# A change to a kernel

A Trainium2 kernel in raw Bass. Each change is traced through the code before it is run; then its result is given, and at the end why.

## The inputs

From the reference program:

~~~python
D_MODEL = 1024
BATCH = 1
SEQ = 256
DEPTH = 1
ATTN_HEADS = 8
HEAD_DIM = D_MODEL // 16
ATTN_WIDTH = ATTN_HEADS * HEAD_DIM
ROPE_DIM = HEAD_DIM // 4
ROPE_THETA = 500000.0
MOBA_BLOCK = 256
MOBA_TOP_K = 3
QUERY_CHUNK = 64
POOL_WINDOWS = (2, 4, 8, 16)
POOL_GROUPS = len(POOL_WINDOWS)
POOL_WIDTH = D_MODEL // 2
POOL_GROUP_DIM = POOL_WIDTH // POOL_GROUPS
N_BRANCHES = 2
IN_WIDTH = 3 * ATTN_WIDTH + POOL_WIDTH + N_BRANCHES * D_MODEL
D_FF = 2816
CONV_WIDTH = 3
EPS = 1e-6
NEG_INF = -1e30
DEPTH_2 = 2
MLA_HEADS = 8
MLA_NOPE = 64
MLA_ROPE = 32
MLA_V = 64
Q_LORA = 384
KV_LORA = 256
ROPE_BASE = 10000.0
DSA_HEADS = 8
DSA_DIM = 64
IDX_HEADS = 8
IDX_DIM = 32
TOPK_MAX = 256
D_MIX = MLA_HEADS * MLA_V + DSA_HEADS * DSA_DIM
N_EXPERTS = 16
N_GROUPS = 4
EXPERTS_PER_GROUP = N_EXPERTS // N_GROUPS
TOP_K_EXPERTS = 2
GROUP_SCORE_K = 2
D_FF_EXPERT = 512
ALPHA = (2.0 * DEPTH_2) ** 0.25
BETA = (8.0 * DEPTH_2) ** -0.25
Q_BLOCK = 128
LN_EPS = 1e-5
RMS_EPS = 1e-6
def setup_inputs(seed=0):
    out = dict(first_inputs(seed))
    for name, value in second_inputs(seed + 1).items():
        if name != "x":
            out[name + "_2"] = value
    return out
def setup_inputs(seed=0):
    import zlib
    import numpy as np
    out = dict(_drawn_inputs(seed))
    spreads = {}
    factors = {'norm_mix_g': 3.395,
     'q_norm_g': 8.0,
     'k_norm_g': 8.0,
     'norm_ffn_g': 2.992,
     'conv_b': 3.099,
     'q_norm_g_2': 8.0,
     'kv_norm_g_2': 8.0,
     'router_bias_2': 4.12}
    for name, (base, spread) in spreads.items():
        noise = np.random.default_rng([zlib.crc32(name.encode()), seed]).standard_normal(out[name].shape)
        drawn = base * np.exp(spread * noise) if base else spread * noise
        out[name] = __import__('jax').numpy.asarray(drawn.astype(out[name].dtype))
    for name, factor in factors.items():
        out[name] = (out[name] * factor).astype(out[name].dtype)
    return out
~~~

## The kernel

This version passes the check below. Parts that the changes do not touch are left out, as marked.

~~~python
from contextlib import ExitStack
import numpy as np
import concourse.bass as bass
from concourse import mybir
F32 = mybir.dt.float32
F32R = mybir.dt.float32r
BF16 = mybir.dt.bfloat16
ACT = mybir.ActivationFunctionType
ALU = mybir.AluOpType
AX = mybir.AxisListType
P = 128
SEQ, D = 256, 1024
HALVES = SEQ // P
DC = D // P
# ... lines 15 to 26 left out
QC, KVC = Q_LORA // P, KV_LORA // P
ROPE2 = KR // 2
MLA_D = HD + KR
IDX_HEADS, IDX_D = 8, 32
# ... lines 31 to 40 left out
EXPERTS, EGROUPS, EPG, TOP_E = 16, 4, 4, 2
SLOTS = 64
# ... lines 43 to 49 left out
N_FIRST, N_GAINS, N_CONV, N_TABLES, N_ROUTER = 7, 2, 2, 3, 2
TAKEN = -3e38
X_CHUNKS = "p (q c) -> p c q"
RING = 3
SLAB = 2048
# ... lines 55 to 76 left out
C_SIN2 = C_COS2 + HALVES * ROPE2
C_TRI = C_SIN2 + HALVES * ROPE2
C_BEFORE = C_TRI + EPG * EPG
C_ONE = C_BEFORE + P
# ... lines 81 to 87 stand in the diff
V_BG = V_G1 + DC
V_G2 = V_BG + 2 * DC
V_PS = V_G2 + DC
V_QA = V_PS + GROUPS
V_KVA = V_QA + LAYERS * QC
V_N = V_KVA + LAYERS * KVC
SEMAPHORES = """x_in first_in gains_in conv_in tables_in router_in ln_in out_stored
# ... lines 95 to 101 left out
 gated ab_summed half_out left_out heads_turned heads_high heads_low x_updated
 scores logits bias_ready probs flipped probs_turned weighted sums_inverted heads_saved
 acc_closed tap2 tap1 taps_g taps_v silu_done act_ready act_hi act_lo
 in_saved0 in_saved1 qup_saved0 qup_saved1 kv_saved0 kv_saved1 pads_zero
# ... lines 106 to 112 stand in the diff
MOE_COUNTS |= {f"moe_{name}": EXPERTS for name in """silu_done act_gated turned turned_copied map_ready out_high out_ready scattered""".split()}
SEMAPHORES += list(MOE_COUNTS)
SEMAPHORES += """late_own late_in late_hot late_gathered late_xg late_raised late_silu late_gated
 late_turned late_act late_map late_lowered late_high late_out""".split()
def constants():
    c = np.zeros((P, C_N), np.float32)
    c[:, C_ID:C_ID + P] = np.eye(P)
    t = np.arange(SEQ)
    for half in range(HALVES):
        q = half * P + np.arange(P)
        at = half * SEQ
        c[:, C_MASK + at:C_MASK + at + SEQ] = np.where(t[None, :] <= q[:, None], 0.0, NEG)
        c[:, C_DIST + at:C_DIST + at + SEQ] = t[None, :] - q[:, None]
        for g, w in enumerate(POOL_WINDOWS):
            s = q
            inside = (s[:, None] <= t[None, :]) & (s[:, None] > t[None, :] - w)
            band = inside / np.minimum(t + 1.0, w)[None, :] - (s[:, None] == t[None, :])
            at = C_BAND + (g * HALVES + half) * SEQ
            c[:, at:at + SEQ] = band
        for n, theta, ccos, csin in ((ROPE1, 500000.0, C_COS1, C_SIN1), (ROPE2, 10000.0, C_COS2, C_SIN2)):
            inv = (np.float32(theta) ** (-np.arange(n, dtype=np.float32) / np.float32(n))).astype(np.float32)
            ang = q.astype(np.float32)[:, None] * inv[None, :]
            c[:, ccos + half * n:ccos + (half + 1) * n] = np.cos(ang)
            c[:, csin + half * n:csin + (half + 1) * n] = np.sin(ang)
    for e in range(EPG):
        for j in range(e):
            c[:, C_TRI + e * EPG + j] = 1.0
    c[:, C_BEFORE:C_ONE] = np.arange(P)[:, None] < np.arange(P)[None, :]
# ... lines 141 to 148 stand in the diff
        self.eng, self.sems, self.count = eng, sems, {}
    def next(self, name, k=1):
        self.count[name] = self.count.get(name, 0) + k
        self.eng.wait_ge(self.sems[name], self.count[name])
    def skip(self, name, k=1):
        self.count[name] = self.count.get(name, 0) + k
# ... lines 155 to 157 left out
def build(nc, A, out):
    ctx = ExitStack()
    with ctx:
        def sb(name, shape, dt=F32):
            return ctx.enter_context(nc.sbuf_tensor(name, shape, dt))
        S = {name: ctx.enter_context(nc.semaphore(name)) for name in SEMAPHORES}
        bank = [ctx.enter_context(nc.psum_tensor(f"bank{i}", [P, 512], F32)) for i in range(8)]
        const = sb("const", [P, C_KEPT])
        vec = sb("vec", [P, V_N])
        conv = sb("conv", [P, TAPS + 1, 2 * FFC])
        router_w = sb("router_w", [P, DC, EXPERTS])
# ... lines 169 to 174 left out
        raw = sb("raw", [P, RING, SLAB])
# ... lines 176 to 178 left out
        with nc.sbuf_tensor("marks", [P, P + 2], BF16) as marks, \
                nc.sbuf_tensor("picked", [P, HALVES * EXPERTS], BF16) as picked:
            pass
        value = sb("value", [P, HALVES, WIDTH])
        with nc.sbuf_tensor("q_r", [P, SLAB], F32R) as q_r, nc.sbuf_tensor("k_r", [P, SLAB], F32R) as k_r:
# ... lines 184 to 186 left out
        one_hot = sb("one_hot", [P, 2, HALVES, EPG, SLOTS], F32R)
        slot_gate = sb("slot_gate", [P, 2])
        rounds = sb("rounds", [P, 1], mybir.dt.int32)
        with nc.sbuf_tensor("attention_slot", [P, SLAB], F32) as attention_slot:
            pass
        logit = sb("logit", [P, 2, SEQ])
# ... lines 193 to 201 left out
        route = sb("route", [P, 8, HALVES * EXPERTS])
        with nc.sbuf_tensor("hi", [P, RING, SLAB], F32R) as hi, \
                nc.sbuf_tensor("lo", [P, RING, SLAB], F32R) as lo, \
# ... lines 205 to 211 stand in the diff
        expert_out = sb("expert_out", [P, 2, 512], F32R)
        slot_to_token = sb("slot_to_token", [P, 2, SEQ], F32R)
        act_t = sb("act_t", [P, 2, FFE // P, SLOTS])
        hot_gate = sb("hot_gate", [P, 2, HALVES, P])
        ident = const[:, C_ID:C_ID + P]
        mask = const[:, C_MASK:C_DIST].rearrange("p (a t) -> p a t", a=HALVES)
        dist = const[:, C_DIST:C_COS1].rearrange("p (a t) -> p a t", a=HALVES)
        before, one = marks[:, 0:P], marks[:, P:P + 1]
        def table(at, n):
            return const[:, at:at + HALVES * n].rearrange("p (a n) -> p a n", a=HALVES)
        cos1, sin1 = table(C_COS1, ROPE1), table(C_SIN1, ROPE1)
        cos2, sin2 = table(C_COS2, ROPE2), table(C_SIN2, ROPE2)
        tri = const[:, C_TRI:C_BEFORE].rearrange("p (e j) -> p e j", e=EPG)
# ... lines 225 to 247 left out
        place = route[:, 3, :]
        def row_chunks(part, half, i):
            return x_rows[:, part, half, 512 * i:512 * (i + 1)].rearrange("p (c q) -> p c q", q=P)
        def x_chunks(half, i):
            return x[:, half, :].rearrange(X_CHUNKS, c=DC)[:, 4 * i:4 * i + 4, :]
        def act_out(t):
            return t.rearrange("s (c p) -> s p c", c=FFE // P)
        def by_slab(t):
# ... lines 256 to 263 stand in the diff
        gain_banks = [bank[0:2], [bank[3], bank[2]]]
        biased, rank = route[:, 3, :], route[:, 5, :]
        TIE = [P, HALVES * EGROUPS, EPG, EPG]
        def slab_of(tile, n, k):
            return lambda width: tile[:, n % RING, 0:k * width].rearrange("p (k n) -> p k n", k=k)
        moe_slots = [wide_b[:]] + [raw[:, i, :] for i in range(RING)]
        moe_slots += [moe_w[:, RING * part + i, :] for i in (2, 0, 1) for part in range(2)]
        moe_slots += [q_t[:].rearrange("p h t -> p (h t)"), k_t[:].rearrange("p h t -> p (h t)")]
        moe_slots += [xn[:].rearrange("p a n -> p (a n)"), flat[:, 2 * FFE:2 * FFE + SLAB], wide_a[:]]
        moe_slots += [attention_slot[:]]
        RAW_SLOT, RING_SLOT, XN_SLOT = 1, 1 + RING, 12
# ... lines 275 to 279 left out
        def high(n):
            return q_r[:] if apart_from_ring(n) else hi[:, n % RING, :]
        def low(n):
            return k_r[:] if apart_from_ring(n) else lo[:, n % RING, :]
# ... lines 284 to 289 left out
        def wait_raw(eng, n, j=None, per=0):
            eng.wait_ge(S[f"raw_in{n % RING}"], 16 * count(n // RING + 1, j, per // RING))
        def wait_slot(eng, name, n, j=None, per=0):
            if (j is not None or n >= RING) and not apart_from_ring(n):
                eng.wait_ge(S[name], count(n - RING + 1, j, per))
        def moe_wait(eng, layer, name, n):
            eng.wait_ge(S[name], layer * MOE_COUNTS[name] + n)
        def further_rounds(eng, layer):
            eng.wait_ge(S["rounds_known"], layer + 1)
# ... lines 299 to 331 left out
        def _(sp):
            def load(n, src, j=None, per=0):
                k, width = src.shape[1], src.shape[2]
                if j is not None or n >= RING:
                    sp.wait_ge(S["lo_done"], count(n - RING + 1, j, per))
                dst = raw[:, n % RING, 0:k * width].rearrange("p (k n) -> p k n", k=k)
                sp.dma_start(dst, src).then_inc(S[f"raw_in{n % RING}"], 16)
# ... lines 339 to 368 left out
            for layer in range(LAYERS):
# ... lines 370 to 385 left out
                def moe_load(m, src):
# ... lines 387 to 395 left out
                    elif m < MOE_SLOTS:
                        sp.wait_ge(S["router_logits"], layer + 1)
# ... lines 398 to 427 left out
        def _(pool):
# ... lines 429 to 432 left out
            nc.gpsimd.memset(one_hot[:].bitcast(F32), 0.0).then_inc(S["fills_set"], 1)
# ... lines 434 to 439 left out
            def rotate(x1, x2, tmp, shape):
# ... lines 441 to 444 left out
                nc.gpsimd.tensor_tensor(x1, tmp(0), tmp(1), ALU.subtract).then_inc(S["rope_summed"], 1)
# ... lines 446 to 452 left out
            pool.dma_start(router_w[:], A["router_w_2"].rearrange("(k p) e -> p k e", p=P)).then_inc(S["router_in"], 16)
            pool.dma_start(router_b[:], A["router_bias_2"].partition_broadcast(P)).then_inc(S["router_in"], 16)
# ... lines 455 to 457 left out
            for layer in range(LAYERS):
# ... lines 459 to 491 left out
                w.skip("rope_summed", 2)
                w.next("turned_a", 8)
                load_ln(A["ln1_g_2"][layer], A["ln1_b_2"][layer])
                for n in range(layer_base(layer) + L_O, layer_base(layer) + L_O + 4):
                    wait_slab(pool, "lo_done", n - 1)
                    wait_slab(pool, "hi_done", n)
                    for i in range(4):
                        part = slice(512 * i, 512 * (i + 1))
                        ins = nc.gpsimd.tensor_tensor(low(n)[:, part], raw[:, n % RING, part],
                                                      high(n)[:, part].bitcast(F32), ALU.subtract)
                    ins.then_inc(S["lo_done"], 1)
                pool.wait_ge(S["weighted"], 2 * HEADS * (2 * layer + 2))
                nc.gpsimd.tensor_copy(marks[:, 0:P + 1], const[:, C_BEFORE:C_ONE + 1]).then_inc(S["marks_made"], 1)
                for i in range(HALVES):
                    root(1, i)
                pool.wait_ge(S["ln_done"], 2 * HALVES * layer + HALVES)
                w.next("compared", 2)
                nc.gpsimd.tensor_tensor(route_pairs[1], route_pairs[1], tri.unsqueeze(1).broadcast_to(TIE), ALU.mult)\
# ... lines 510 to 515 stand in the diff
                for i in range(HALVES):
                    root(1, i)
        @block.scalar
        def _(act):
            w = Waits(act, S)
            split = [0]
            def split_hi(n, j=None, per=0, size=SLAB):
                wait_raw(act, n, j, per)
                wait_slot(act, "slab_used", n, j, per)
                nc.scalar.copy(high(n)[:, 0:size], raw[:, n % RING, 0:size]).then_inc(S["hi_done"], 1)
            def split_quarter(n, i):
# ... lines 527 to 529 left out
                part = slice(512 * i, 512 * (i + 1))
                ins = nc.scalar.copy(high(n)[:, part], raw[:, n % RING, part])
                if i == 3:
                    ins.then_inc(S["hi_done"], 1)
                    split[0] += 1
            def splits_to(n):
                while split[0] <= min(n, S_END - 1):
                    m = split[0]
                    short = (m - S_BLOCK2) % PER_LAYER if m >= S_BLOCK2 else -1
                    size = {L_IN_C: DC * (IN2 - D - 512), L_UK: 1024, L_UV: 1024}.get(short, SLAB)
                    size = 3 * 4 * MLA_D if short in (L_QUP, L_QUP + 1) else size
                    split_hi(m, size=size)
                    split[0] += 1
# ... lines 543 to 558 left out
            def table_params():
                act.dma_start(const[:, C_MASK:C_KEPT], A["constants"][:, C_MASK:C_KEPT]).then_inc(S["tables_in"], 16)
# ... lines 561 to 573 left out
            def feature_major(chunks, gain=None, low=False, to=xs):
                for b in range(0, chunks, 2):
                    k = min(2, chunks - b)
                    w.next("fm_turned")
                    src = fm_bank(fm[0], low)[:, 0:k * SEQ].rearrange("p (c t) -> p c t", c=k)
                    if gain is None:
                        nc.scalar.copy(to[:, b:b + k, 0:SEQ], src).then_inc(S["fm_hi"], 1)
                    else:
                        for c in range(k):
                            nc.scalar.activation(xs[:, b + c, 0:SEQ], src[:, c, :], ACT.Copy,
                                                 scale=vec[:, gain(b + c):gain(b + c) + 1]).then_inc(S["fm_hi"], 1)
                    fm[0] += 1
# ... lines 586 to 610 left out
            def save_half(n, name, saves):
                wait_slab(act, "slab_used", n)
                for dst, src in saves:
                    nc.scalar.copy(dst, src).then_inc(S[name], 1)
# ... lines 615 to 618 left out
            nc.scalar.copy(vec[:], bank[0][:, 0:V_N]).then_inc(S["params_copied"], 1)
# ... lines 620 to 668 left out
            for g in range(GROUPS):
                nc.scalar.activation(xs[:, 4 + g, 0:SEQ], bank[6 + g // 2][:, (g % 2) * SEQ:(g % 2 + 1) * SEQ],
                                     ACT.Copy, scale=vec[:, V_PS + g:V_PS + g + 1]).then_inc(S["mixed_hi"], 1)
# ... lines 672 to 677 left out
            for i in range(4):
                w.next("ab_summed")
                nc.scalar.copy(xs[:, 2 * i:2 * i + 2, 0:SEQ], mix[:, 2 * i:2 * i + 2, :]).then_inc(S["mixed_hi"], 1)
# ... lines 681 to 685 left out
            def ffn_step(n, par, j, jj=None):
# ... lines 687 to 689 left out
                for side in (0, 1):
# ... lines 691 to 695 left out
                    for c in range(2):
                        at = j * 2 + side * FFC + c
                        nc.scalar.activation(y[:, side, c, :], bank[side][:, c * SEQ:(c + 1) * SEQ], ACT.Identity,
                                             bias=conv[:, TAPS, bass.ds(at, 1)],
                                             scale=conv[:, 2, bass.ds(at, 1)]).then_inc(S["tap2"], 1)
# ... lines 701 to 703 left out
                nc.scalar.copy(act_s[:, par, :, 0:SEQ], y[:, 1, :, :]).then_inc(S["act_hi"], 1)
# ... lines 705 to 708 left out
            split[0] = S_BLOCK2
            splits_to(S_BLOCK2 + L_IN + 1)
            earlier = None
            for layer in range(LAYERS):
                b = layer_base(layer)
                feature_major(DC)
# ... lines 715 to 725 left out
                w.skip("in_saved0", 1)
                w.skip("in_saved1", 3)
                splits_to(b + L_QUP + 1)
                save_half(b + L_IN_B + 1, "in_saved0", [(proj[:, 0, D:D + 512], bank[4][:])])
                def turned_b(at):
                    act.wait_ge(S["turned_b"], 6 * layer + at + 1)
                    nc.scalar.copy(sparse_t[:, 2 * TURN_B[at]:2 * TURN_B[at] + 2, :],
                                   bank[6][:].rearrange("p (c t) -> p c t", c=2)).then_inc(S["copied_even"], 1)
                def idx_relu(i):
# ... lines 735 to 737 left out
                    nc.scalar.activation(logit[:, i % 2, 0:keys], bank[6 + i % 2][:, 0:keys], ACT.Relu,
                                         scale=IDX_D ** -0.5).then_inc(S["idx_relu"], 1)
# ... lines 740 to 743 left out
                feature_major(QC + KVC, lambda c: V_QA + QC * layer + c if c < QC else V_KVA + KVC * layer + c - QC,
# ... lines 745 to 761 left out
                for i in range(4):
                    w.next("turned_a")
                    nc.scalar.copy(q_t[:, 2 * i:2 * i + 2, :], bank[4 + 2 * (i % 2)][:].rearrange("p (c t) -> p c t", c=2))\
# ... lines 765 to 772 stand in the diff
                    nc.scalar.copy(dst, src).then_inc(S["heads_high"], 1)
                def heads_beside(i):
                    if i in (1, 2):
                        heads_high(i - 1)
# ... lines 777 to 782 left out
                def rows_high(half):
                    act.wait_ge(S["ln_done"], 2 * HALVES * layer + 1 + half)
                    for i in range(2):
                        nc.scalar.copy(row_chunks(0, half, i), x_chunks(half, i)).then_inc(S["rows_hi"], 1)
# ... lines 787 to 800 stand in the diff
                                   from_[:].rearrange("p (c e s) -> p e c s", c=2, e=EPG)).then_inc(S["moe_xg_ready"], 1)
                def silu(e):
                    moe_wait(act, layer, "moe_used", first_pair(e) + 4)
                    if e:
                        moe_wait(act, layer, "moe_act_gated", e)
                    nc.scalar.activation(silu_e, bank[e % 2][0:SLOTS, :], ACT.Silu).then_inc(S["moe_silu_done"], 1)
                def turned_copied(e):
                    moe_wait(act, layer, "moe_turned", e + 1)
                    nc.scalar.copy(act_t[:, e % 2], bank[3][:, 0:SEQ].rearrange("p (c s) -> p c s", s=SLOTS))\
                        .then_inc(S["moe_turned_copied"], 1)
                def out_copied(e):
# ... lines 812 to 815 left out
                    nc.scalar.activation(expert_out[:, 0, :], bank[2][:], ACT.Copy, scale=slot_gate[:, e % 2:e % 2 + 1])\
# ... lines 817 to 830 left out
                split[0] = b + PER_LAYER
                splits_to(b + PER_LAYER)
                out_copied(EXPERTS - 1)
                def late_expert(e, t):
                    act.wait_ge(S["late_gathered"], t + 1)
                    nc.scalar.copy(xg[:, 0, 0], bank[0][:].rearrange("p (c s) -> p c s", c=DC)).then_inc(S["late_xg"], 1)
# ... lines 837 to 839 left out
                    nc.scalar.copy(act_t[:, 0], bank[3][:, 0:SEQ].rearrange("p (c s) -> p c s", s=SLOTS))\
# ... lines 841 to 843 left out
                    nc.scalar.activation(expert_out[:, 0, :], bank[2][:], ACT.Copy, scale=slot_gate[:, 0:1])\
# ... lines 845 to 851 left out
        def _(dve):
            w = Waits(dve, S)
            split = [0]
            tt = nc.vector.tensor_tensor
            def split_lo(n, j=None, per=0, size=SLAB):
                wait_slab(dve, "hi_done", n, j, per)
                tt(low(n)[:, 0:size], raw[:, n % RING, 0:size], high(n)[:, 0:size].bitcast(F32),
                   ALU.subtract).then_inc(S["lo_done"], 1)
# ... lines 860 to 876 left out
            def feature_major(chunks, gain=None, low=False, to=xs):
                for b in range(0, chunks, 2):
                    k = min(2, chunks - b)
                    w.next("fm_hi", 1 if gain is None else k)
                    src = fm_bank(fm[0], low)[:, 0:k * SEQ].rearrange("p (c t) -> p c t", c=k)
                    if gain is None:
                        tt(to[:, b:b + k, SEQ:2 * SEQ], src, to[:, b:b + k, 0:SEQ].bitcast(F32), ALU.subtract)\
                            .then_inc(S["fm_lo"], 1)
                    else:
                        for c in range(k):
                            ins = nc.vector.scalar_tensor_tensor(
                                out=xs[:, b + c, SEQ:2 * SEQ], in0=src[:, c, :],
                                scalar=vec[:, gain(b + c):gain(b + c) + 1],
                                in1=xs[:, b + c, 0:SEQ].bitcast(F32), op0=ALU.mult, op1=ALU.subtract)
                        ins.then_inc(S["fm_lo"], 1)
                    fm[0] += 1
            def rotate(x1, x2, c, s, tmp, shape, step="rope"):
                c, s = (t.unsqueeze(2).broadcast_to(shape) for t in (c, s))
                for dst, a, t in ((0, x1, c), (1, x2, s), (2, x2, c), (3, x1, s)):
                    tt(tmp(dst), a, t, ALU.mult).then_inc(S["rope_products"], 1)
                w.next("rope_products", 4)
                tt(x1, tmp(0), tmp(1), ALU.subtract).then_inc(S["rope_summed"], 1)
                tt(x2, tmp(2), tmp(3), ALU.add).then_inc(S["rope_summed"], 1)
# ... lines 900 to 943 left out
            def router():
                def step(ins):
                    ins.then_inc(S["router_step"], 1)
# ... lines 947 to 952 left out
                dve.wait_ge(S["router_in"], 16 * N_ROUTER)
# ... lines 954 to 960 left out
                tt(route_pairs[1], other, own, ALU.is_equal).then_inc(S["compared"], 1)
                tt(route_pairs[0], other, own, ALU.is_gt).then_inc(S["compared"], 1)
                two = [P, n_groups, 2, 2]
                sums = route[:, 6:8, :].rearrange("p i n -> p (i n)")[:, 0:6 * n_groups].rearrange("p (g s) -> p g s", s=6)
                tt(sums[:, :, 0:4].rearrange("p g (i j) -> p g i j", i=2), v[:, :, 0:2].unsqueeze(3).broadcast_to(two),
                   v[:, :, 2:4].unsqueeze(2).broadcast_to(two), ALU.add).then_inc(S["router_step"], 1)
                tt(sums[:, :, 4:6], v[:, :, 0:EPG:2], v[:, :, 1:EPG:2], ALU.add).then_inc(S["router_step"], 1)
# ... lines 968 to 985 left out
                nc.vector.scalar_tensor_tensor(out=by_group(picked[:]), in0=by_group(rank), scalar=TOP_E - 0.5,
                                               in1=is_top.unsqueeze(2).broadcast_to([P, n_groups, EPG]),
                                               op0=ALU.is_lt, op1=ALU.mult).then_inc(S["chosen"], 1)
            def counted_place():
                w.next("chosen")
                nc.vector.tensor_scalar(route[:, 4, :], picked[:], -ELSEWHERE, ELSEWHERE, ALU.mult, ALU.add)\
                    .then_inc(S["router_step"], 1)
                w.next("router_step")
                w.next("counted")
                tt(place, route[:, 4, :], bank[3][:, 0:HALVES * EXPERTS], ALU.add).then_inc(S["router_step"], 1)
                w.next("router_step")
            def shares():
                def step(ins):
                    ins.then_inc(S["router_step"], 1)
# ... lines 1000 to 1008 left out
            def rounds_needed():
                def step(ins):
                    ins.then_inc(S["router_step"], 1)
# ... lines 1012 to 1018 left out
                nc.vector.tensor_copy(rounds[:], route[:, 1, 0:1]).then_inc(S["rounds_known"], 1)
            iota = const[:, C_IOTA:C_IOTA + SLOTS]
            def rows_lo(half):
                for i in range(2):
                    w.next("rows_hi")
                    tt(row_chunks(1, half, i), x_chunks(half, i), row_chunks(0, half, i).bitcast(F32), ALU.subtract)\
                        .then_inc(S["rows_lo"], 1)
            def experts(layer, earlier):
# ... lines 1027 to 1034 left out
                def gated_slots(e):
                    if e >= 2:
                        moe_wait(dve, layer, "moe_turned", e - 1)
                    for half in range(HALVES):
                        at = EXPERTS * half + e
                        nc.vector.tensor_scalar(hot_gate[:, e % 2, half, :].rearrange("p (v s) -> p v s", v=2),
                                                iota.unsqueeze(1).broadcast_to([P, 2, SLOTS]), place[:, at:at + 1],
                                                route[:, 0, at:at + 1], ALU.is_equal, ALU.mult).then_inc(S["moe_hot_ready"], 1)
                def gated(e):
# ... lines 1044 to 1046 left out
                    tt(act_out(act_e), by_slab(bank[e % 2][SLOTS:P, :]), by_slab(silu_e), ALU.mult).then_inc(S["moe_act_gated"], 1)
# ... lines 1048 to 1090 left out
                def late_expert(e, t):
# ... lines 1092 to 1095 left out
                    for half in range(HALVES):
                        own = place[:, bass.ds(e + EXPERTS * half, 1)].broadcast_to([P, SLOTS])
                        tt(one_hot[:, 0, half, 0, :], iota, own, ALU.is_equal).then_inc(S["late_own"], 1)
# ... lines 1099 to 1105 left out
                    tt(act_out(act_e), by_slab(bank[1][SLOTS:P, :]), by_slab(silu_e), ALU.mult).then_inc(S["late_gated"], 1)
# ... lines 1107 to 1128 left out
            tt(sq, qk_heads, qk_heads, ALU.mult).then_inc(S["qk_summed"], 1)
# ... lines 1130 to 1141 left out
            for i in range(2):
# ... lines 1143 to 1146 left out
                tt(part, part, gain, ALU.mult).then_inc(S["qk_gained"], 1)
# ... lines 1148 to 1174 left out
            for g in range(GROUPS):
                nc.vector.scalar_tensor_tensor(
                    out=xs[:, 4 + g, SEQ:2 * SEQ], in0=bank[6 + g // 2][:, (g % 2) * SEQ:(g % 2 + 1) * SEQ],
                    scalar=vec[:, V_PS + g:V_PS + g + 1], in1=xs[:, 4 + g, 0:SEQ].bitcast(F32),
                    op0=ALU.mult, op1=ALU.subtract).then_inc(S["mixed_lo"], 1)
# ... lines 1180 to 1185 left out
            def mixed_low(i):
                w.next("mixed_hi")
                tt(xs[:, 2 * i:2 * i + 2, SEQ:2 * SEQ], mix[:, 2 * i:2 * i + 2, :],
                   xs[:, 2 * i:2 * i + 2, 0:SEQ].bitcast(F32), ALU.subtract).then_inc(S["mixed_lo"], 1)
            w.next("gated", 4)
            for i in range(4):
# ... lines 1192 to 1200 left out
                tt(mix[:, 2 * i:2 * i + 2, :], mix[:, 2 * i:2 * i + 2, :], part, ALU.add).then_inc(S["ab_summed"], 1)
            mixed_low(3)
            splits_to(S_OUT + 3)
            def add_to_x(first, half):
                for i in range(2):
                    part = x[:, half, 512 * i:512 * (i + 1)]
                    tt(part, part, bank[first + 2 * half + i][:], ALU.add).then_inc(S["x_updated"], 1)
# ... lines 1208 to 1220 left out
            def ffn_step(n, par, j, jj=None):
# ... lines 1222 to 1240 left out
                tt(y[:, 1, :, :], y[:, 0, :, :], y[:, 1, :, :], ALU.mult).then_inc(S["act_ready"], 1)
# ... lines 1242 to 1255 left out
            for layer in range(LAYERS):
# ... lines 1257 to 1319 left out
                for half in range(HALVES):
                    keys = P * (half + 1)
                    dst = score[:, half, 0:keys]
                    tt(dst, dst, mask[:, half, 0:keys], ALU.add).then_inc(S["idx_masked"], 1)
# ... lines 1324 to 1352 left out
                def heads_low(i):
                    w.next("heads_high")
                    dst, src = heads_of(i, 1)
                    tt(dst, src, heads_of(i, 0)[0].bitcast(F32), ALU.subtract).then_inc(S["heads_low"], 1)
# ... lines 1357 to 1362 left out
                def ln_mean(norm, i):
# ... lines 1364 to 1374 left out
                    tt(stat[:, 1, 6 + i:7 + i], stat[:, 0, 2 * i:2 * i + 1], stat[:, 0, 2 * i + 1:2 * i + 2], ALU.add)\
# ... lines 1376 to 1384 left out
                def columns(norm, which):
                    if norm:
                        return [(slice(512 * c, 512 * (c + 1)), gain_banks[which][c][:]) for c in range(2)]
                    return [(slice(512 * c, 512 * (c + 1)), ln_gb[:, which, 512 * c:512 * (c + 1)]) for c in range(2)]
# ... lines 1389 to 1399 left out
                for i in range(HALVES):
# ... lines 1401 to 1405 left out
                        w.next("ln_in", 32)
                    ln_scale(0, i)
                    ln_variance(i)
                    ln_shift(0, i)
# ... lines 1410 to 1421 stand in the diff
                for i in range(HALVES):
                    w.next("acc_closed")
                    ln_mean(1, i)
                w.skip("ln_in", 32)
# ... lines 1426 to 1435 left out
        def _(pe):
            w = Waits(pe, S)
            mm = nc.tensor.matmul
            def turn(dst, src):
                return nc.tensor.transpose(dst, src, ident[0:src.shape[0], 0:src.shape[0]])
            fm = [0]
            def turn_pair(b, chunks, src, low):
                w.upto("fm_lo", fm[0] - FM_BANKS + 1)
                for c in range(b, min(b + 2, chunks)):
                    for half in range(HALVES):
                        at = (c - b) * SEQ + half * P
                        ins = turn(fm_bank(fm[0], low)[:, at:at + P], src(c, half))
                ins.then_inc(S["fm_turned"], 1)
                fm[0] += 1
            def feature_major(chunks, src, ahead=DC, low=False):
                first = fm[0]
                turned = [ahead]
                for b in range(0, min(chunks, ahead), 2):
                    turn_pair(b, chunks, src, low)
                def chunk_there(c):
                    if c % 2 == 0:
                        if c + ahead == turned[0] < chunks:
                            turn_pair(turned[0], chunks, src, low)
                            turned[0] += 2
                        w.upto("fm_lo", first + c // 2 + 1)
                return chunk_there
            def fm_ready():
                w.upto("fm_lo", fm[0])
            def by_columns(n):
                def there(half, c):
                    if c % (DC // 2) == 0:
                        pe.wait_ge(S["ln_done" if c else "ln_left"], n + 1 + half)
                return there
# ... lines 1469 to 1471 left out
            def feature_major_by_half(src, there):
                first = fm[0]
                w.upto("fm_lo", first)
                for half in range(HALVES):
                    for c in range(DC):
                        there(half, c)
                        at = (c % 2) * SEQ + half * P
                        ins = turn(fm_bank(first + c // 2)[:, at:at + P], src(c, half))
                        if half and c % 2:
                            ins.then_inc(S["fm_turned"], 1)
                fm[0] += DC // 2
                def chunk_there(c):
                    if c % 2 == 0:
                        w.upto("fm_lo", first + c // 2 + 1)
                return chunk_there
# ... lines 1487 to 1577 left out
            def busy(n, to):
                for _ in range(n):
                    mm(to[:], zeros[:], zeros[:, 0:1].broadcast_to([P, 512]), start=True, stop=True)
# ... lines 1581 to 1592 left out
            turn(bank[0][:, 0:V_N], rows).then_inc(S["turned_params"], 1)
            busy(13, bank[1])
            w.next("normed", HALVES)
            fm_chunk = feature_major(DC, lambda c, half: xn[:, half, c * P:(c + 1) * P], ahead=8)
# ... lines 1597 to 1654 left out
            fm_chunk = feature_major(4, lambda c, half: xn[:, half, c * P:(c + 1) * P], ahead=4)
# ... lines 1656 to 1671 left out
            fm_chunk = feature_major_by_half(lambda c, half: xn[:, half, c * P:(c + 1) * P], normed_half)
# ... lines 1673 to 1691 left out
            for layer in range(LAYERS):
                b = layer_base(layer)
                if layer:
                    fm_chunk = feature_major_by_half(lambda c, half: x[:, half, c * P:(c + 1) * P],
                                                     by_columns(2 * HALVES * layer - HALVES))
                else:
                    w.next("x_updated", 8)
                    fm_chunk = feature_major(DC, lambda c, half: x[:, half, c * P:(c + 1) * P], ahead=4)
# ... lines 1700 to 1703 left out
                fm_chunk = feature_major(QC + KVC, lambda c, half: xn[:, half, c * P:(c + 1) * P], ahead=4, low=True)
# ... lines 1705 to 1757 left out
                for i in range(4):
                    for src, to, copied in ((q_up, bank[4 + 2 * (i % 2)], "copied_q"),
                                            (k_up, bank[5 + 2 * (i % 2)], "copied_k")):
                        w.upto(copied, 4 * layer + i - 1 if i else 0)
                        for c in range(2):
                            for half in range(HALVES):
                                at = c * SEQ + half * P
                                ins = turn(to[:, at:at + P], src[:, half, 2 * i + c, :])
# ... lines 1766 to 1795 left out
                def turn_heads(i):
                    for at, (c, half) in enumerate([(2 * i + c, half) for c in range(2) for half in range(HALVES)] if i < 2
                                                   else [(4 + c, i - 2) for c in range(4)]):
                        to = bank[6 + i if i < 2 else 2 + i]
                        ins = turn(to[:, at * P:(at + 1) * P], xn[:, half, c * P:(c + 1) * P])
# ... lines 1801 to 1814 left out
                          lambda h: sparse_t[:, T_DK + h % 2, :],
                          lambda h, c: proj[:, c, AT_DV:AT_DV + HD], beside=out_beside)
                pe.wait_ge(S["logits"], units[0])
                out_groups(1, 0, 4)
# ... lines 1819 to 1839 stand in the diff
                w.next("marks_made")
                w.next("chosen")
                first, second = (picked[:, EXPERTS * half:EXPERTS * (half + 1)] for half in range(HALVES))
                all_ones = one.broadcast_to([P, P])
                mm(bank[3][:, 0:EXPERTS], before, first, start=True, stop=True)
                mm(bank[3][:, EXPERTS:2 * EXPERTS], all_ones, first, start=True, stop=False)
                mm(bank[3][:, EXPERTS:2 * EXPERTS], before, second, start=False, stop=True)
                mm(bank[3][:, 2 * EXPERTS:3 * EXPERTS], all_ones, first, start=True, stop=False)
                ins = mm(bank[3][:, 2 * EXPERTS:3 * EXPERTS], all_ones, second, start=False, stop=True)
                ins.then_inc(S["counted"], 1)
                busy(4, bank[2])
                def gather_step(g, f, to):
                    moe_wait(pe, layer, "moe_one_hot", HALVES * (g + 1))
                    for c in range(2):
                        chunk = slice((2 * f + c) * P, (2 * f + c + 1) * P)
                        for half in range(HALVES):
                            for part in range(2):
                                ins = mm(to[:, c * 256:(c + 1) * 256], x_rows[:, part, half, chunk],
                                         one_hot[:, g % 2, half], start=half == 0 and part == 0,
# ... lines 1859 to 1863 left out
                def raise_half(to, rows_, gate, up, h):
                    for k in range(4):
                        kk = 4 * h + k
                        mm(to[0:SLOTS, :], rows_[:, kk, :], gate[:, k, :], start=kk == 0, stop=kk == DC - 1)
                        ins = mm(to[SLOTS:P, :], rows_[:, kk, :], up[:, k, :], start=kk == 0, stop=kk == DC - 1)
                    return ins
                def lower_half(act, down, h):
                    for k in range(2):
                        kk = 2 * h + k
                        for c in range(2):
                            ins = mm(bank[2][SLOTS * c:SLOTS * (c + 1), :], act[:, kk, :],
                                     down[:, k, 512 * c:512 * (c + 1)], start=kk == 0, stop=kk == 3)
                    return ins
                def turn_hot(at):
                    for half in range(HALVES):
                        ins = turn(bank[3][:, SEQ + half * P:SEQ + (half + 1) * P], hot_gate[:, at, half, :])
# ... lines 1880 to 1885 left out
                def add_out(at):
                    for half in range(HALVES):
                        for split_ in range(2):
                            for c in range(2):
                                part = slice(SLOTS * c, SLOTS * (c + 1))
                                ins = mm(acc[half][c][:], slot_to_token[part, at, half * P:(half + 1) * P],
# ... lines 1892 to 1922 left out
                pe.wait_ge(S["rows_lo"], 2 * HALVES * (layer + 1))
# ... lines 1924 to 1995 left out
~~~

## The check

Each version is built for the chip and then run in the instruction-level simulator with its race detector on. The run must end, and the outputs must be finite and agree with the reference within bounds. A version can fail by a data race, a semaphore race, a deadlock, NaN or inf, wrong values, a read of memory that it has not written, or a refusal by the build. The simulator fills memory that was never written with NaN and refuses most reads of bytes that still belong to an earlier tile.

## Change 1, to the kernel above

~~~diff
--- before.py
+++ after.py
@@ -81,7 +81,7 @@
 C_IOTA = C_ONE + 1
 C_FULL = C_IOTA + SLOTS
 C_FOLD = C_FULL + SEQ // SLOTS - 1
-C_KEPT = C_FOLD + EXPERTS
+C_KEPT = C_FOLD
 C_BAND = C_KEPT
 C_N = C_BAND + GROUPS * HALVES * SEQ
 V_G1 = 0
@@ -106,7 +106,7 @@
  kr_spread turned_a copied_q copied_k stage_zero staged turned_b copied_even copied_odd
  idx_scores idx_relu idx_added idx_masked topk_step sel_step
  gains_spread ln_added ln_mean_step ln_scaled ln_left ln_done
- router_w_hi router_w_lo router_parts parts_copied router_logits router_exp router_step compared rank_step ranked chosen marks_made counted rounds_known rows_hi rows_lo""".split()
+ x_turned x_turned_even x_turned_odd router_logits router_exp router_step compared rank_step ranked chosen marks_made counted rounds_known rows_hi rows_lo""".split()
 MOE_COUNTS = {"moe_used": MOE_SLABS, "moe_one_hot": HALVES * EGROUPS, "moe_gathered": 4 * EGROUPS,
               "moe_xg_ready": 4 * EGROUPS - 2, "moe_xg_odd": 2, "moe_hot_ready": HALVES * EXPERTS}
 MOE_COUNTS |= {f"moe_in{i}": 16 * len(range(i, MOE_SLABS, MOE_SLOTS)) for i in range(MOE_SLOTS)}
@@ -141,8 +141,6 @@
     c[:, C_ONE] = 1.0
     c[:, C_IOTA:C_FULL] = np.arange(SLOTS)
     c[:, C_FULL:C_FOLD] = SLOTS * np.arange(1, SEQ // SLOTS)
-    for part in range(2):
-        c[part * EXPERTS:(part + 1) * EXPERTS, C_FOLD:C_KEPT] = np.eye(EXPERTS)
     return c
 class Waits:
     def __init__(self, eng, sems):
@@ -205,7 +203,7 @@
                 nc.sbuf_tensor("act_r", [P, 2 * 2 * 2 * SEQ], F32R) as act_r, \
                 nc.sbuf_tensor("gates", [P, 2 * DC, SEQ], F32) as gates:
             pass
-        with nc.sbuf_tensor("rings", [P, 2 * RING, SLAB], F32), nc.sbuf_tensor("xr", [P, DC, 2 * SEQ], F32R) as xr:
+        with nc.sbuf_tensor("rings", [P, 2 * RING, SLAB], F32), nc.sbuf_tensor("x_t", [P, DC, SEQ], F32) as x_t:
             pass
         moe_w = sb("moe_w", [P, 2 * RING, SLAB])
         xg = sb("xg", [P, 2, EPG, DC, SLOTS])
@@ -256,8 +254,9 @@
             return t.rearrange("s (p c) -> s p c", c=FFE // P)
         def act_chunk(t, c):
             return t[:, c * P:(c + 1) * P]
-        router_s = one_hot[:].rearrange("p b a e s -> p (b a e s)").rearrange("p (k s) -> p k s", k=DC)
-        logit_parts = logit[0:2 * EXPERTS, 0, :]
+        def turned_rows(half, b):
+            at = slice(half * P, (half + 1) * P)
+            return x_t[:, 2 * b:2 * b + 2, at], bank[4 + b][:].rearrange("p (c t) -> p c t", c=2)[:, :, at]
         route_pairs = [value[:, 1, 256 * i:256 * i + HALVES * EGROUPS * EPG * EPG]
                        .rearrange("p (g e j) -> p g e j", e=EPG, j=EPG) for i in range(2)]
         gain_rows = [value[32 * i:32 * i + 1].rearrange("p a n -> p (a n)") for i in range(2)]
@@ -510,6 +509,10 @@
                     .then_inc(S["rank_step"], 1)
                 w.next("rank_step")
                 nc.gpsimd.tensor_tensor(route_pairs[0], route_pairs[0], route_pairs[1], ALU.add).then_inc(S["ranked"], 1)
+                for i in range(2):
+                    pool.wait_ge(S["rows_hi"], 2 * HALVES * layer + 3 + i)
+                    nc.gpsimd.tensor_tensor(row_chunks(1, 1, i), x_chunks(1, i), row_chunks(0, 1, i).bitcast(F32),
+                                            ALU.subtract).then_inc(S["rows_lo"], 1)
                 moe_wait(pool, layer, "moe_hot_ready", 1)
                 for row, src in zip(gain_rows, (A["ln2_g_2"][layer], A["ln2_b_2"][layer])):
                     pool.dma_start(row, src.unsqueeze(0)).then_inc(S["ln_in"], 16)
@@ -765,8 +768,6 @@
                         .then_inc(S["copied_q"], 1)
                     w.skip("turned_a")
                 attention(after=lambda i: split_quarter(b + L_O + (i - 4) // 4, (i - 4) % 4) if 4 <= i < 16 else None)
-                act.wait_ge(S["router_in"], 16 * N_ROUTER)
-                nc.scalar.copy(router_s[:, :, 0:EXPERTS], router_w[:]).then_inc(S["router_w_hi"], 1)
                 def heads_high(i):
                     act.wait_ge(S["heads_turned"], 4 * layer + i + 1)
                     dst, src = heads_of(i, 0)
@@ -787,14 +788,19 @@
                 centred_squares(0)
                 wait_slab(act, "slab_used", b + L_O + 1)
                 rows_high(0)
+                def rows_turned(half, b):
+                    act.wait_ge(S["x_turned"], 8 * layer + 4 * half + b + 1)
+                    dst, src = turned_rows(half, b)
+                    nc.scalar.copy(dst, src).then_inc(S["x_turned_odd" if b % 2 else "x_turned_even"], 1)
+                for b in range(4):
+                    rows_turned(0, b)
                 centred_squares(1)
-                feature_major(DC, to=xr)
+                rows_turned(1, 0)
+                rows_turned(1, 2)
+                w.next("router_logits")
+                nc.scalar.activation(route[:, 0, :], bank[3][:, 0:HALVES * EXPERTS], ACT.Exp, scale=-1.0)\
+                    .then_inc(S["router_exp"], 1)
                 rows_high(1)
-                w.next("router_parts")
-                nc.scalar.copy(logit_parts, bank[0][0:2 * EXPERTS, 0:SEQ]).then_inc(S["parts_copied"], 1)
-                w.next("router_logits")
-                nc.scalar.activation(route[:, 0, :], bank[1][:, 0:HALVES * EXPERTS], ACT.Exp, scale=-1.0)\
-                    .then_inc(S["router_exp"], 1)
                 def gathered_step(g, f, from_):
                     moe_wait(act, layer, "moe_gathered", 4 * g + f + 1)
                     nc.scalar.copy(xg[:, g % 2, :, 2 * f:2 * f + 2, :],
@@ -1410,12 +1416,11 @@
                     if i == 0:
                         rows_lo(0)
                 w.next("ln_done", HALVES)
-                w.next("router_w_hi")
-                dve.wait_ge(S["router_in"], 16 * N_ROUTER)
-                tt(router_s[:, :, EXPERTS:2 * EXPERTS], router_w[:], router_s[:, :, 0:EXPERTS].bitcast(F32),
-                   ALU.subtract).then_inc(S["router_w_lo"], 1)
-                feature_major(DC, to=xr)
-                rows_lo(1)
+                for b in (1, 3):
+                    dve.wait_ge(S["x_turned"], 8 * layer + 4 + b + 1)
+                    dst, src = turned_rows(1, b)
+                    nc.vector.tensor_copy(dst, src).then_inc(S["x_turned_odd"], 1)
+                w.skip("rows_hi", 2)
                 router()
                 split[0] = b + PER_LAYER
                 earlier = experts(layer, earlier)
@@ -1819,21 +1824,24 @@
                 w.next("heads_saved")
                 turn_heads(3)
                 out_groups(1, 4, 2 * DC)
-                busy(15, bank[2])
-                fm_chunk = feature_major_by_half(lambda c, half: x[:, half, c * P:(c + 1) * P],
-                                                 by_columns(2 * HALVES * layer))
-                w.next("router_w_hi")
-                w.next("router_w_lo")
-                for k in range(DC):
-                    fm_chunk(k)
-                    for part in range(2):
-                        ins = mm(bank[0][:, 0:SEQ], router_s[:, k, :], xr[:, k, part * SEQ:(part + 1) * SEQ],
-                                 start=k == 0 and part == 0, stop=k == DC - 1 and part == 1)
-                ins.then_inc(S["router_parts"], 1)
-                w.next("parts_copied")
+                there = by_columns(2 * HALVES * layer)
+                pe.wait_ge(S["router_in"], 16 * N_ROUTER)
                 for half in range(HALVES):
-                    ins = mm(bank[1][:, EXPERTS * half:EXPERTS * (half + 1)], logit_parts[:, half * P:(half + 1) * P],
-                             const[0:2 * EXPERTS, C_FOLD:C_KEPT], start=True, stop=True)
+                    for c in range(DC):
+                        there(half, c)
+                        at = (c % 2) * SEQ + half * P
+                        ins = turn(bank[4 + c // 2][:, at:at + P], x[:, half, c * P:(c + 1) * P])
+                        if c % 2:
+                            ins.then_inc(S["x_turned"], 1)
+                    if half == 0:
+                        busy(3, bank[2])
+                    for c in range(DC):
+                        if c % 2 == 0:
+                            w.next(("x_turned_even", "x_turned_odd")[c // 2 % 2])
+                        ins = mm(bank[3][:, EXPERTS * half:EXPERTS * (half + 1)], x_t[:, c, half * P:(half + 1) * P], router_w[:, c, :],
+                                 start=c == 0, stop=c == DC - 1)
+                    if half == 0:
+                        busy(4, bank[2])
                 ins.then_inc(S["router_logits"], 1)
                 open_acc()
                 busy(11, bank[2])
~~~

### Trace

1. Hunks in order.
 - `C_KEPT = C_FOLD`: `const` loses 16 columns and `C_BAND` moves down by 16.
 - Semaphores: four router names go; `x_turned`, `x_turned_even` and `x_turned_odd` come.
 - `constants()`: the fold identity goes.
 - `xr` [P, 8, 512] F32R becomes `x_t` [P, 8, 256] F32 at the same offset behind `rings`.
 - `router_s` and `logit_parts` go; `turned_rows` pairs `x_t` with banks 4 to 7.
 - Pool: half 1 of `rows_lo`, two subtractions.
 - ACT: the `router_w` copy goes; `rows_turned` comes, the exp reads bank 3, and `rows_high(1)` moves behind it.
 - DVE: two copies of half 1; the router split and `rows_lo(1)` go.
 - PE: a turn and fp32 logits per half, into bank 3.

2. Constants. The last kept write is `c[:, C_FULL:C_FOLD]`, three columns. The table load `const[:, C_MASK:C_KEPT]` takes the same slice on both sides, and `C_BAND`/`C_N` follow by name. The only printed reader of the fold columns was the removed matmul, so the hunk closes.

3. Where does `x_t` lie? `rings` is 2*3*2048 floats, the size of `moe_w`. `xg` follows `moe_w`, so `x_t` (8*256 = 2048 floats, 8 KiB) lies over `xg[:, 0]` (4*8*64 = 2048 floats). `xr` covered 16 KiB from the same start, so no new bytes are touched. Could ACT's first `gathered_step` write `xg` while PE still reads `x_t`? It waits on `moe_gathered`, which PE increments after the logits matmuls. The Trainium skill says matmuls start and complete in program order, so the wait covers the reads. In layer 1, the copies into `x_t` wait on `x_turned` values 9 and up, raised by PE after its layer 0 reads of `xg`.

4. Is all of `x_t` written before it is read? `turned_rows(half, b)` covers chunks 2b and 2b+1 and 128 columns. ACT does half 0 b = 0..3 and half 1 b = 0, 2; DVE does half 1 b = 1, 3. That makes all 8 pieces. The source view `bank[4+b]` as (c=2, t=256), sliced by `at`, matches the turn's `(c % 2) * SEQ + half * P`. For c = 5, half 1: bank 6, columns 384:512, copied into `x_t[:, 5, 128:256]`. This agrees.

5. `x_turned` counts: PE increments at c = 1, 3, 5, 7, so four per half and eight per layer. ACT waits `8*layer + 4*half + b + 1`: layer 0 half 0 gives 1..4; half 1 b = 0, 2 gives 5, 7. DVE waits 6 and 8; in layer 1, 14 and 16. All values match, with a single incrementer.

6. `x_turned_odd` has two incrementers, ACT and DVE. Can DVE's increments meet a wait meant for ACT's? PE in half 0 waits even 1, odd 1, even 2, odd 2, and in half 1 even 3, odd 3, even 4, odd 4. DVE's first increment needs `x_turned` >= 6, raised by a half 1 turn. PE issues that turn only after passing odd >= 2, hence after both ACT increments. In layer 1 ACT's fifth comes after `x_turned` 10, which PE raises after passing odd >= 4. Every value has one source order, so there is no semaphore race here.

7. `rows_lo` also gets two incrementers: DVE two for half 0, Pool two for half 1. The printed wait is `rows_lo` >= 4*(layer+1), the full total. Pool's wait for `rows_hi` >= 4*layer+3 needs `rows_high(1)`, behind `router_logits`, behind DVE's odd copies, which stand after `rows_lo(0)`. So the order is fixed. DVE's `w.skip("rows_hi", 2)` keeps its count at 4 per layer.

8. Deadlock? ACT runs `rows_high(0)`, four half 0 copies, `centred_squares(1)`, then half 1 copies. The half 0 copies need PE turns that need only half 0's `ln_left`/`ln_done`, which `rows_high(0)` already awaited ahead of `centred_squares(1)` in the old order. DVE's half 1 statistics then get their squares. PE turns all eight half 1 chunks before waiting for copies. The exp waits only for `router_logits`; `rows_high(1)` follows. Pool reaches its subtractions after `ranked`, which needs DVE's `compared`, not `rows_lo`. PE's counting matmuls need `chosen`, not `rows_lo`. No cycle appears.

9. Removed waits. PE, ACT and DVE each drop four `fm` pairs per layer together, so their `fm` counters still agree. `router_in`: PE now has its own wait for 32 before reading `router_w`; DVE's wait inside `router()` stays. `one_hot` loses its router tenant, and its later DVE writes still follow `router_logits` through the exp.

10. PSUM within the block. PE turns half 1 into banks 4 to 7 only after all four half 0 copies are confirmed, so those copies do not meet the new turns. In half 1 ACT reads banks 4 and 6 while DVE reads 5 and 7; PE has left each bank before its count rises. `open_acc` comes after all even and odd waits.

11. Bank 3. Half 0 uses columns 0:16, half 1 columns 16:32. Half 1's `start=c == 0` clears the bank's bits, not its data, and half 0's group has ended, so its sums stand. The exp reads after `router_logits`. The next printed write of bank 3, the `counted` matmuls, waits for `chosen`, which follows from the exp.

12. Could bank 3 still hold half 1's attention output, with DVE adding it to `x`, when half 0's logits are written? The destinations of `out_groups` and DVE's reads are left out. The old `busy(15, bank[2])` followed `out_groups(1, ...)` at once, so bank 2 was free of live half 1 sums; bank 3 is not shown either way. The same gap covers heads in banks 4 to 7, read by `heads_low`, whose consumers inside `out_groups` are left out. No printed line gives a conflict.

13. Operand rules. Both matmul inputs are F32, 128 by 128 and 128 by 16, into 16 columns of one bank. The PSUM copies are on ACT and DVE. Pool's subtraction touches SBUF only (`x`, `x_rows`), with an F32R output as in its `low(n)` subtraction. Its read of `x` precedes PE's gathers, and `acc_closed` comes after those, so the later update of `x` is ordered. Full fp32 logits replace split sums, so the values should hold.

14. Weighing: no printed line yields a fault. The riskiest new access is half 0's logits write into bank 3 while half 1 is still being normalised; what orders it is partly unseen. For `x_t` shared by ACT and DVE, the closing line is `w.next(("x_turned_even", "x_turned_odd")[c // 2 % 2])`. The forecast is a pass, with a bank 3 race as the main remaining danger.

Verdict before the run: it passes the check (chance of passing: 77 in 100).

### Result

The version failed with a data race.

~~~text
RaceCondition: Single-core race (core 0)
READ(raw) without proper synchronization with prior op WRITE(raw) that updates raw_in0 to 400, but this READ only waited on raw_in0 >= 384. The prior op is SDMA packets on HWDGE queue of SP (qSPDynamicHW) engines 0,1,2,3,4,5,6,7,8,9,10,11,12,13,14,15 (#171 on engine 0).
Prior Instruction I-393 :  SP DMACopy wait:S[lo_done]>=70 out=[dt.float32@raw_set:[[6144, 128], [1024, 2], [1, 1024]]] in=[dt.float32@in_w_in_2_set+1646592:[[1608, 128], [205824, 2], [1, 1024]]] queue=qSPDynamicHW mode=Copy oob_is_err=True cce_op=AluOpType.bypass single_packet=False ant_dge_precooked=True  update:S[raw_in0]+=16
Current Instruction I-1945 : ACT TensorCopy wait:S[slab_used]>=16 out=[dt.float32r@hi_set:[[6144, 128], [1, 2048]]] in=[dt.float32@raw_set:[[6144, 128], [1, 2048]]]  update:S[hi_done]++1
~~~

## Trying a fix

SP's I-393 loads layer 1's first slab into `raw` slot 0. Its `lo_done` wait of 70 gives n = 72, so `raw_in0` reaches 16 * 25 = 400. ACT's I-1945 waits `slab_used` >= 16, the wait for n = 18, whose `wait_raw` asks only 112; the 384 is ACT's earlier knowledge.

The change's `for b in range(4)` rebinds `b = layer_base(layer)` to 3. With I-393's n = 72 as `b + PER_LAYER`, 3 + `PER_LAYER` = 18 implies a base of 57 and `PER_LAYER` = 15. `splits_to` then splits 18 instead of 72. DVE's `for b in (1, 3)` makes the same slip before its own `split[0] = b + PER_LAYER`.

Both loops need another variable, which restores every later use of `b`. PE's and Pool's new loops use `c` and `i`.

~~~diff
--- before.py
+++ after.py
@@ -793,6 +793,6 @@
                     dst, src = turned_rows(half, b)
                     nc.scalar.copy(dst, src).then_inc(S["x_turned_odd" if b % 2 else "x_turned_even"], 1)
-                for b in range(4):
-                    rows_turned(0, b)
+                for pair in range(4):
+                    rows_turned(0, pair)
                 centred_squares(1)
                 rows_turned(1, 0)
@@ -1417,7 +1417,7 @@
                         rows_lo(0)
                 w.next("ln_done", HALVES)
-                for b in (1, 3):
-                    dve.wait_ge(S["x_turned"], 8 * layer + 4 + b + 1)
-                    dst, src = turned_rows(1, b)
+                for pair in (1, 3):
+                    dve.wait_ge(S["x_turned"], 8 * layer + 4 + pair + 1)
+                    dst, src = turned_rows(1, pair)
                     nc.vector.tensor_copy(dst, src).then_inc(S["x_turned_odd"], 1)
                 w.skip("rows_hi", 2)
~~~

With `b` left at the layer's base, ACT splits slab 72 after `raw_in0` >= 400 and `slab_used` >= 70, and DVE's split counter matches. No semaphore count, operand or space total moves. The run had already got through layer 0's router turns and logits without a report. What remains is layer 1, where the first stop could hide a fault over bank 3 or over `x_t` on top of `xg`; a pass is likely. Chance of passing: 90 in 100.

The patched version passed the check.

The pass confirms that the two renames cure the reported race, and that no second fault showed behind it in layer 1; the patched version was not run on a chip. No wait is added and nothing of the change is given up. The DVE rename was not tested alone. Against the failing version the wait values of ACT's prefetch split do move, from 112 and 16 for slab 18 to 400 and 70 for slab 72, so the sentence above that no semaphore count moves holds only for the counts that the change intended. That 384 is ACT's earlier knowledge rests on left-out lines and is only likely. No other printed loop of the change rebinds `b`.

## Why change 1 failed

A Python `for` statement makes no scope of its own: its variable belongs to the enclosing function and keeps its last value. That rule decides the case, and it is read from the code. Before the change the pair loop stood inside `feature_major`, whose `b` was local to that helper.

A chip would be harmed: the Trainium skill's DMA page says data has landed only at the full increment, and ACT would copy the slot without awaiting the load.

The trace in hindsight. No step visited the scope of the loop variables. Step 4 took `rows_turned` and the DVE loop as lists of chunks to cover and found the coverage complete. It treated `b` as if it mattered only to those copies.

The diff itself prints `split[0] = b + PER_LAYER` a few lines below the DVE loop, and the kernel prints `b = layer_base(layer)`, `split[0] = b + PER_LAYER` and `splits_to(b + PER_LAYER)` for ACT.

Step 8 stopped at `rows_high(1)` and did not run ACT on to the prefetch split. The semaphore counts of steps 5 to 7 hold. Step 14 is false where it says that no printed line yields a fault: the two loops and the printed reads of `b` after them yield it. Its feared bank 3 race was not the fault reported, and the patched version keeps the bank 3 lines and passes.

To carry over. When a change adds a loop to a function, whether new or inlined from a helper, check each new loop variable against names of the enclosing function that are still read later, and recompute slab numbers and semaphore thresholds from the value the loop leaves behind.
